# A change to a kernel

A Trainium2 kernel in raw Bass. Each change is traced through the code before it is run; then its result is given, and at the end why.

## The inputs

From the reference program:

~~~python
D_MODEL = 1024
BATCH = 1
SEQ = 256
DEPTH = 2
GRID_W = 64
CTX_LEN = 256
N_EVEN = (DEPTH + 1) // 2
N_ODD = DEPTH // 2
EPS = 1e-6
ROPE_BASE = 10000.0
BLOCK = 128
F_GROUPS = 4
F_GROUP_DIM = 128
F_WIDTH = F_GROUPS * F_GROUP_DIM
MLA_HEADS = 8
MLA_NOPE = 64
MLA_ROPE = 32
MLA_V = 64
MLA_Q_RANK = 384
MLA_KV_RANK = 256
MLA_WIDTH = MLA_HEADS * MLA_V
MLA_SCALE = 1.0 / math.sqrt(MLA_NOPE + MLA_ROPE)
EVEN_SPLITS = (F_WIDTH, F_WIDTH, MLA_Q_RANK, MLA_KV_RANK, MLA_ROPE, MLA_WIDTH)
EVEN_IN = sum(EVEN_SPLITS)
KV_COL0 = 2 * F_WIDTH + MLA_Q_RANK
KV_COL1 = KV_COL0 + MLA_KV_RANK + MLA_ROPE
EVEN_OUT = F_WIDTH + MLA_WIDTH
GQA_HEADS = 16
GQA_KV_HEADS = 4
GQA_GROUP = GQA_HEADS // GQA_KV_HEADS
GQA_HEAD_DIM = 64
WINDOW = 128
GQA_Q = GQA_HEADS * GQA_HEAD_DIM
GQA_KV = GQA_KV_HEADS * GQA_HEAD_DIM
GQA_WIDTH = GQA_Q
GQA_SCALE = 1.0 / math.sqrt(GQA_HEAD_DIM)
ODD_SPLITS = (GQA_Q, GQA_KV, GQA_KV, GQA_WIDTH)
ODD_IN = sum(ODD_SPLITS)
HEAD_DIM = 64
N_BRANCH = 4
def setup_inputs(seed=0):
    out = dict(first_inputs(seed))
    for name, value in second_inputs(seed + 1).items():
        if name != "x":
            out[name + "_2"] = value
    return out
def setup_inputs(seed=0):
    import zlib
    import numpy as np
    out = dict(_drawn_inputs(seed))
    spreads = {}
    factors = {'ctx': 3.235,
     'b_mod': 4.642,
     'norm_g': 8.0,
     'e_q_norm': 8.0,
     'e_w_qb': 4.067,
     'e_kv_norm': 8.0,
     'o_sink': 8.0,
     'b_ada_2': 3.238,
     'pool_scale_2': 24.47,
     'b_up_2': 8.0}
    for name, (base, spread) in spreads.items():
        noise = np.random.default_rng([zlib.crc32(name.encode()), seed]).standard_normal(out[name].shape)
        drawn = base * np.exp(spread * noise) if base else spread * noise
        out[name] = __import__('jax').numpy.asarray(drawn.astype(out[name].dtype))
    for name, factor in factors.items():
        out[name] = (out[name] * factor).astype(out[name].dtype)
    return out
~~~

## The kernel

This version passes the check below. Parts that the changes do not touch are left out, as marked.

~~~python
from contextlib import ExitStack
import concourse.bass as bass
from concourse import mybir
F32 = mybir.dt.float32
F32R = mybir.dt.float32r
I32 = mybir.dt.int32
ALU = mybir.AluOpType
ACT = mybir.ActivationFunctionType
AX_X = mybir.AxisListType.X
P = 128
D = 1024
KD = D // P
N = 256
TC = N // P
TALL = 2 * TC
COLS = 512
# ... lines 17 to 22 left out
FH = 4
# ... lines 24 to 47 left out
WSLOTS, WCOLS = 3, 4 * COLS
FQ_HIGH, FQ_LOW, FK_HIGH, FK_LOW = 0, 32, 64, 96
FROWS = FK_LOW + FH
def halves(*names):
    return [(name, h) for name in names for h in range(2)]
# ... lines 53 to 66 stand in the diff
              ("scale1", 2, False), ("gate0", 2, True), ("gate1", 1, True),
              ("next shift", 1, False), ("next scale", 1, False)]
PE_MODS = 2
START_ORDER = [(c, 2 * h + q) for h in range(2) for c in range(PE_MODS) for q in range(2)]
LAYER_MODS = [("g1", 1, True), ("sh2", 1, False), ("sc2", 1, False), ("g2", 1, True),
              ("next shift", 1, False), ("next scale", 1, False)]
def mod_jobs(mods, c, group):
    _, streams, rows = mods[c]
    if not rows:
        return [(("mod", c), group)]
    return [(("mod", c, v, h), group) for v in range(streams) for h in range(2)]
def first_jobs():
    lo, hi, last = (0, 1, 2, 3), (4, 5, 6, 7), (7,)
    jobs = [(("vec",), last)]
# ... lines 81 to 128 left out
def layer_jobs(last=False):
    lo, hi = (0, 1, 2, 3), (4, 5, 6, 7)
    jobs = [(("xT", t, b), hi) for t in range(TC) for b in range(2)] + [(("cols",), (7,))]
# ... lines 132 to 135 left out
    for g in range(8):
# ... lines 137 to 143 left out
        else:
            jobs += gate_jobs(g, lo)
        if g < 4:
            jobs += [(("PT", g, j), (6, 7)) for j in range(2)]
# ... lines 148 to 155 stand in the diff
        if j == 1:
            jobs += [(("down", t, h), (4 + 2 * t + h,)) for t in range(TC) for h in range(2)]
        if j == 8 and not last:
            jobs += mod_jobs(LAYER_MODS, 4, lo) + mod_jobs(LAYER_MODS, 5, lo)
# ... lines 160 to 163 left out
def place_jobs(jobs):
    turn, held, place = {}, [0] * 8, {}
    for name, group in jobs:
        n = turn.get(group, 0)
        turn[group] = n + 1
# ... lines 169 to 175 left out
LAST_PLACE, _ = place_jobs(layer_jobs(last=True))
COUNTS = {
# ... lines 178 to 184 left out
    "exponent_ready": (1, 0), "ctanh_done": (1, 0), "rotated": (0, 2), "forget_act": (0, 1), "forget_ready": (0, 1),
    "forget_zero": (2, 0), "masks_ready": (1, 0), "silu_ready": (1, 0), "split_free": (len(FIRST_SPLIT), len(SPLIT_SLABS)),
# ... lines 187 to 192 stand in the diff
        self.layer = layer
        self.last = layer == LAYERS - 1
        self.place = FIRST_PLACE if layer is None else LAST_PLACE if self.last else LAYER_PLACE
        self.mods = FIRST_MODS if layer is None else LAYER_MODS
# ... lines 197 to 200 left out
    def at(self, name, n):
        return self.of(*COUNTS[name], n)
# ... lines 203 to 205 left out
    def slab(self, name):
        n = self.slabs.index(name)
        if self.layer is None:
            return n % WSLOTS, n // WSLOTS
        s = (len(FIRST_SLABS) + n) % WSLOTS
        return s, self.of(len(FIRST_SLABS[s::WSLOTS]), len(LAYER_SLABS) // WSLOTS, n // WSLOTS)
# ... lines 212 to 225 left out
        self.eng, self.sem, self.n, self.start, self.sec = eng, sem, 0, 0, None
    def section(self, sec, per=0):
        self.sec, self.per = sec, per
        self.start, self.n = self.start + self.n, 0
    def link(self, ins):
        self.n += 1
        ins.then_inc(self.sem, 1)
        self.eng.wait_ge(self.sem, self.sec.of(self.start, self.per, self.n))
def program(nc, t, out):
    ctx = ExitStack()
    with ctx:
        def sb(name, shape, dt=F32, where=ctx):
            return where.enter_context(nc.sbuf_tensor(name, shape, dt))
        def sem(name):
            return ctx.enter_context(nc.semaphore(name))
        bank = [ctx.enter_context(nc.psum_tensor(f"bank{b}", [P, COLS], F32)) for b in range(8)]
# ... lines 242 to 245 left out
        wring = sb("weight_ring", [P, WSLOTS, WCOLS])
# ... lines 247 to 252 left out
        mcol = sb("modulation_columns", [P, 2, 2 * KD])
        mcol2 = sb("modulation_columns_2", [P, 2, KD])
        grow1 = sb("gate_row", [P, D])
# ... lines 256 to 294 left out
        def sums(sec, c, v=0):
# ... lines 296 to 351 left out
        hyb = ExitStack()
        xn = sb("xn", [P, TC, D], where=hyb)
        whigh = sb("weights_high", [P, SSLOTS, WCOLS], F32R, where=hyb)
        wlow = sb("weights_low", [P, SSLOTS, WCOLS], F32R, where=hyb)
        uhigh = sb("uT_high", [P, KD, N], F32R, where=hyb)
        ulow = sb("uT_low", [P, KD, N], F32R, where=hyb)
# ... lines 358 to 360 left out
        lrow = sb("layer_rows", [R_N, P], where=hyb)
        lcol = sb("layer_columns", [P, R_N], where=hyb)
        hcol = sb("halved_gate_bias", [P, 32], where=hyb)
        fbias = sb("forget_bias", [FH, 1], where=hyb)
# ... lines 365 to 375 stand in the diff
        term = sb("branch_terms", [P, 2, COLS], where=hyb)
        rtmp = sb("rotary_products", [P, 2, 8, 16], where=hyb)
        mlp = ExitStack()
        hhigh = sb("hidden_high", [P, 2, 4, N], F32R, where=mlp)
        hlow = sb("hidden_low", [P, 2, 4, N], F32R, where=mlp)
        mlp.close()
# ... lines 382 to 387 stand in the diff
        xflat = xn[:, :, :].rearrange("p t n -> p (t n)")
        mqk = xflat[:, 0:TC * COLS].rearrange("p (t n) -> p t n", t=TC)
# ... lines 390 to 394 left out
        w_full = [sem(f"w_full{s}") for s in range(WSLOTS)]
        w_free = [sem(f"w_free{s}") for s in range(WSLOTS)]
# ... lines 397 to 406 left out
        S = {name: sem(name) for name in COUNTS}
        def w_slab(name, h, l):
            def cut(w, c0, n, k0, kn):
                return w.rearrange("(k p) n -> p k n", p=P)[:, k0:k0 + kn, c0:c0 + n], kn, n
# ... lines 411 to 441 left out
        def w_view(sec, name, h):
            slot = sec.slab((name, h))[0]
            _, kn, n = w_slab(name, h, 0)
            return wring[:, slot, 0:kn * n].rearrange("p (k n) -> p k n", k=kn)
        def split_view(sec, name, h):
            slot = sec.split((name, h))[1]
            _, kn, n = w_slab(name, h, 0)
            rings = (whigh_o, wlow_o) if sec.layer is None else (whigh, wlow)
            return [ring[:, slot, 0:kn * n].rearrange("p (k n) -> p k n", k=kn) for ring in rings]
        def in_place_view(name, h):
            slot = Section().slab((name, h))[0]
            n = EVEN_SPLIT.index((name, h))
            _, kn, cols = w_slab(name, h, 0)
# ... lines 455 to 469 left out
        def _(sp):
            def load(sec, name, h):
                slot, before = sec.slab((name, h))
                if sec.layer is not None or before > 0:
                    sp.wait_ge(w_free[slot], before)
                src, _, _ = w_slab(name, h, sec.layer)
                sp.dma_start(w_view(sec, name, h), src).then_inc(w_full[slot], 16)
# ... lines 477 to 492 left out
        def _(pool):
            order = Order(pool, S["pool_order"])
            def mod_start(sec, c):
# ... lines 496 to 499 left out
                for v in range(sec.mods[c][1] if sec.layer is not None or c >= PE_MODS else 0):
                    order.link(pool.memset(sums(sec, c, v), 0.0))
                    pool.dma_start(sums(sec, c, v)[0:1, :], bias[c0:c0 + D].unsqueeze(0)).then_inc(acc_init[b], 16)
            def mod_chunks(sec, c, *chunks):
                w, _, c0 = mod_source(sec, c)
                for q in chunks or range(4):
                    slot, before = sec.chunk(c, q)
                    if sec.layer is not None or before > 0:
                        pool.wait_ge(m_free[slot], before)
                    pool.dma_start(mring[:, slot, :].rearrange("p (k n) -> p k n", k=2),
                                   w.rearrange("(k p) n -> p k n", p=P)[:, 2 * q:2 * q + 2, c0:c0 + D]
                                   ).then_inc(m_full[slot], 16)
# ... lines 512 to 516 left out
            def start_chunks(half):
                for n, (c, q) in enumerate(START_ORDER):
                    if q // 2 != half:
                        continue
                    w, _, c0 = mod_source(sec, c)
# ... lines 522 to 532 left out
            def tile_roots(m, tiles=(0, 2, 1, 3)):
                for k, c in enumerate(tiles):
                    inverse_root(m + k, c)
# ... lines 536 to 557 left out
            for row in (FK_HIGH, FK_LOW):
                pool.memset(fleft[row:row + FH, :].bitcast(F32), -1.0).then_inc(S["forget_zero"], 1)
                pool.wait_ge(S["forget_zero"], 1 + (row == FK_LOW))
            tile_roots(8)
            for l in range(LAYERS):
# ... lines 563 to 577 left out
                for j in range(2, 8):
# ... lines 579 to 584 left out
                    if j == 4:
                        mod_chunks(sec, 3, 1)
# ... lines 587 to 598 stand in the diff
                    tile_roots(5)
        @block.tensor
        def _(pe):
            sec = Section()
            def start(job):
                b, before = sec.bank(job, 0)
                if sec.layer is not None or before > 0:
                    pe.wait_ge(free[b], before)
                return bank[b]
# ... lines 608 to 622 left out
            def done(ins, job):
                signal(ins, full[sec.bank(job, 0)[0]])
            def copied(job):
                b, n = sec.bank(job, 1)
                pe.wait_ge(free[b], n)
# ... lines 628 to 638 left out
            def slab(name, h):
                slot, before = sec.slab((name, h))
# ... lines 641 to 646 stand in the diff
                pe.wait_ge(w_full[slot], before * 16 + 16)
                return w_view(sec, name, h)
# ... lines 649 to 655 left out
            def multiply(o, a, b, **kw):
                if isinstance(a, list):
                    return product_of_parts(o, a, b, **kw)
                return product(o, a, b, **kw)
            def cut(w, k, c0, n):
                if isinstance(w, list):
                    return [part[:, k, c0:c0 + n] for part in w]
                return w[:, k, c0:c0 + n]
# ... lines 664 to 670 left out
            def reduce_part(c, *parts):
                _, streams, rows = sec.mods[c]
                slot, before = sec.chunk(c, 3)
                pe.wait_ge(m_free[slot], before + 1)
                for v in parts or range(streams):
                    if rows:
                        for h in range(2):
                            o = start(("mod", c, v, h))
                            ins = product(o[:, :], ones, sums(sec, c, v)[:, COLS * h:COLS * h + COLS],
                                            start=True, stop=True)
                            done(ins, ("mod", c, v, h))
                    else:
                        o = start(("mod", c)) if v == 0 else bank[sec.bank(("mod", c), 0)[0]]
                        for k in range(KD):
                            ins = product(o[:, v * KD + k:v * KD + k + 1], sums(sec, c, v)[:, P * k:P * k + P],
                                            ones[:, 0:1], start=True, stop=True)
                        if v == streams - 1:
                            done(ins, ("mod", c))
                    if v == streams - 1:
                        signal(ins, S["acc_used"])
            def features_out(names, jobs, src, ntok, per, width=P, wait=lambda k: None):
                outs = [start(j) for j in jobs]
                for h in range(2):
                    w = slab(*names[h])
                    for m in range(len(jobs) * per):
                        o = outs[m // per][0:width, (m % per) * ntok:(m % per + 1) * ntok]
                        for k in range(4):
                            if m == 0:
                                wait(4 * h + k)
# ... lines 700 to 705 left out
            def tokens_out(names, jobs, src, width, c0=0, kn=4, wait=lambda k: None):
                outs = [start(j) for j in jobs]
                nh = len(names)
                for h in range(nh):
                    w = slab(*names[h])
                    for i, o in enumerate(outs):
                        for k in range(kn):
                            if i == 0:
                                wait(kn * h + k)
# ... lines 715 to 719 left out
            def tokens_out_by_tile(names, jobs, src, between=lambda i: None):
                outs = [start(j) for j in jobs]
# ... lines 722 to 735 left out
            def keep_busy(o, n):
                for _ in range(n):
                    product(o[:, 0:N], ones, kst[:, 0:N], start=True, stop=True)
            def turn(o, src, n, rows=P):
                return track(pe.transpose(o, src, ident[0:rows, 0:rows]))
# ... lines 741 to 744 left out
            def turn_x(name, src, ks, n0):
                pe.wait_ge(S["xn_ready"], sec.at("xn_ready", n0))
# ... lines 747 to 926 left out
            def turn_tile(i, outs):
                pe.wait_ge(S["xn_ready"], sec.at("xn_ready", TALL + i + 1))
                for n, o in enumerate(outs):
                    for j in range(2):
                        ins = turn(o[:, N * j + P * (i % TC):N * j + P * (i % TC) + P],
                                   xn_o[:, i, P * (2 * n + j):P * (2 * n + j) + P], P)
                    if i % TC == TC - 1:
                        done(ins, ("oxT", 4 * (i // TC) + n))
# ... lines 935 to 938 left out
            def h_split(stream):
                def wait(k):
                    if k % 2 == 0:
                        pe.wait_ge(S["u_ready"], 4 * stream + k // 2 + 1)
                return wait
            tokens_out(both("oq0"), [("oq", 0, i) for i in range(TC)], h_tokens, COLS, wait=h_split(0))
# ... lines 945 to 949 left out
            tokens_out(both("okv"), [("okv", i) for i in range(TALL)], h_tokens, COLS, wait=h_split(1))
# ... lines 951 to 1035 left out
            for l in range(LAYERS):
                sec = Section(l)
                u = lambda k: [uhigh[:, k, :], ulow[:, k, :]]
                ui = lambda k, i: [uhigh[:, k, P * i:P * i + P], ulow[:, k, P * i:P * i + P]]
                def u_split(n):
                    def wait(k):
# ... lines 1042 to 1066 stand in the diff
                    for k in ks:
                        ins = product(o[:, :], whole[:, 4 * h + k, P * tt:P * tt + P], w[:, k, :],
                                      start=(h + k == 0), stop=(h == 1 and k == 3))
                    if h == 1 and 3 in ks:
# ... lines 1071 to 1085 left out
                def both_tiles(k):
                    if k % 4 == 0:
                        pe.wait_ge(S["u_ready"], sec.at("u_ready", 3 + k // 4))
                def mixed_tile(name, parts, wait=lambda k: None):
                    outs = [start(p[0]) for p in parts]
                    for h in range(2):
                        w = slab(name, h)
                        for (job, c0, n, tok), o in zip(parts, outs):
                            for m in range(2):
                                for k in range(4):
                                    first, final = h + k == 0, h == 1 and k == 3
                                    if m == 0 and c0 == 0:
                                        wait(4 * h + k)
# ... lines 1099 to 1167 left out
                for g in range(8):
# ... lines 1169 to 1172 left out
                        tiles = [start(("S", g, j)) for j in range(2)]
# ... lines 1174 to 1204 left out
                    if g < 4:
                        for j in range(2):
                            pe.wait_ge(S["p_ready"], sec.at("p_ready", 2 * g + j + 1))
                            o = start(("PT", g, j))
                            for i in range(3):
                                ins = turn(o[:, P * i:P * i + P], prob[:, j, P * i:P * i + P], P)
                            done(ins, ("PT", g, j))
                    if g == 1:
                        reduce_part(0)
# ... lines 1214 to 1228 stand in the diff
                    if j == 1:
                        downs = {(i, h): start(("down", i, h)) for i in range(TC) for h in range(2)}
# ... lines 1231 to 1263 left out
        def _(act):
# ... lines 1265 to 1267 left out
            def ready(job):
                b, n = sec.bank(job, 1)
                act.wait_ge(full[b], n)
                return bank[b]
            def release(ins, job):
                ins.then_inc(free[sec.bank(job, 0)[0]], 1)
# ... lines 1274 to 1284 left out
            act.activation(masks[:, 2, :], window, ACT.Copy).then_inc(S["masks_ready"], 1)
            with nc.allow_non_contiguous_dma(reason="256 positions, one to a partition"):
                act.dma_start(posi[:, :], t["positions_2"].rearrange("o (t p) -> p (o t)", p=P)).then_inc(pos_in, 16)
            def copied(job):
                b, n = sec.bank(job, 1)
                act.wait_ge(free[b], n)
            def high_part(name, h):
                slot, before = sec.slab((name, h))
                n, s = sec.split((name, h))
                act.wait_ge(w_full[slot], before * 16 + 16)
                if sec.layer is not None or n >= SSLOTS:
                    act.wait_ge(S["split_free"], sec.at("split_free", n + 1 - SSLOTS))
                _, kn, cols = w_slab(name, h, 0)
                ring = whigh_o if sec.layer is None else whigh
                c0 = 0
                if (name, h) in IN_PIECES:
                    c0 = kn * cols // 2
                    act.activation(ring[:, s, 0:c0], wring[:, slot, 0:c0], ACT.Copy).then_inc(S["piece_high"], 1)
                act.activation(ring[:, s, c0:kn * cols], wring[:, slot, c0:kn * cols], ACT.Copy
                               ).then_inc(S["high_ready"], 1)
            def high(*names):
                for name in names:
                    for h in range(2):
                        high_part(name, h)
            copied(("vec",))
            act.activation(ctanh[:, :], vcol[:, 0:24], ACT.Tanh, scale=0.5).then_inc(S["ctanh_done"], 1)
            def modulate_stream(v):
                for n in range(4 * v, 4 * v + 4):
                    o = ready(("oxT", n))
                    if n >= 2:
                        act.wait_ge(S["u_ready"], n - 1)
# ... lines 1316 to 1321 left out
            def tanh_tile(job, last_but_one, dst):
# ... lines 1323 to 1325 left out
                act.activation(dst, o[:, :], ACT.Tanh, scale=0.5).then_inc(S["tanh_done"], 1)
            def gate_rows(c, dst, scale=1.0, parts=(0,)):
                for v in parts:
                    for h in range(2):
                        o = ready(("mod", c, v, h))
                        ins = act.activation(dst[v][:, COLS * h:COLS * h + COLS], o[:, :], ACT.Copy, scale=scale)
                        release(ins, ("mod", c, v, h))
            def copy_out(job, dst, src, scale=1.0):
                release(act.activation(dst, src, ACT.Copy, scale=scale), job)
            def high_e(name, h):
                slot, before = sec.slab((name, h))
                n = EVEN_SPLIT.index((name, h))
                act.wait_ge(w_full[slot], before * 16 + 16)
# ... lines 1339 to 1440 left out
            for i in range(TALL):
                o = ready(("okv", i))
                if i < TC:
                    act.activation(ov[:, i, :], o[:, GKV * HD:2 * GKV * HD], ACT.Copy).then_inc(S["okv_act"], 1)
# ... lines 1445 to 1456 left out
            for p in range(GPAIRS + 1):
                b = p % 2
                for j in range(2):
                    if p < GPAIRS:
# ... lines 1461 to 1468 left out
                        act.activation(esink[:, b, TC * j:TC * j + TC], negmax[:, b, TC * j:TC * j + TC], ACT.Exp,
                                       bias=sink[:, 0, h:h + 1]).then_inc(S["exp_done"], 1)
# ... lines 1471 to 1514 left out
            copied(("mod", 7))
# ... lines 1516 to 1529 stand in the diff
                            load_biases(l)
                high("in0")
                if l == 0:
                    load_pools(l)
# ... lines 1534 to 1547 stand in the diff
                    o = ready(job)
                    for m in range(2):
                        ins = act.activation(dst[:, m, :], o[:, N * m:N * m + N], ACT.Identity,
                                             bias=lcol[:, row + m:row + m + 1])
# ... lines 1552 to 1573 left out
                if l == 0:
# ... lines 1575 to 1577 left out
                    act.activation(fright[FQ_LOW:FQ_LOW + FH, :, :], selh, ACT.Copy).then_inc(S["sel_ready"], 1)
                act.activation(forget[:, 3, :], forget[:, 2, :], ACT.Ln, bias=1.0).then_inc(S["forget_act"], 1)
                def gate_tanh(j):
                    for i in range(2):
# ... lines 1582 to 1586 left out
                        for m in range(2):
                            c = 4 * j + 2 * i + m
# ... lines 1589 to 1594 stand in the diff
                            o = ready(("S", g, j))
                            act.wait_ge(S["max_ready"], sec.at("max_ready", 2 * g + j + 1))
                            for i in range(TC):
                                c, n = P * i, P * (i + 1)
# ... lines 1599 to 1604 stand in the diff
                    else:
                        high_part("o0", 0)
                        gate_tanh(7)
                        high_part("o0", 1)
                    if g < 4:
                        for j in range(2):
                            o = ready(("PT", g, j))
# ... lines 1612 to 1626 stand in the diff
                            c = R_UP + 4 * j + 2 * i + m
                            ins = act.activation(hdn[:, j % 2, 2 * i + m, :], o[:, N * m:N * m + N], ACT.Relu,
                                                 bias=lcol[:, c:c + 1])
                        release(ins, ("up", j, i))
# ... lines 1631 to 1637 left out
        def _(dve):
# ... lines 1639 to 1642 left out
            def ready(job):
                b, n = sec.bank(job, 1)
                dve.wait_ge(full[b], n)
                return bank[b]
            def release(ins, job):
                ins.then_inc(free[sec.bank(job, 0)[0]], 1)
            def copied(job):
                b, n = sec.bank(job, 1)
                dve.wait_ge(free[b], n)
            def gemv(c, q):
                b = c % 2
                _, streams, _ = sec.mods[c]
                slot, before = sec.chunk(c, q)
                dve.wait_ge(m_full[slot], before * 16 + 16)
# ... lines 1657 to 1660 left out
                for k in range(2):
                    for v in range(streams):
# ... lines 1663 to 1666 left out
                        if k == 1 and v == streams - 1:
                            ins.then_inc(m_free[slot], 1)
                            dve.wait_ge(m_free[slot], before + 1)
# ... lines 1670 to 1687 left out
            def mod_columns(c, dst, scale, gains=None):
                _, streams, _ = sec.mods[c]
                o = ready(("mod", c))
                for v in range(streams):
                    src, d = o[:, KD * v:KD * v + KD], dst[:, scale, KD * v:KD * v + KD]
                    if not scale:
                        ins = dve.tensor_copy(d, src)
                    elif gains is None:
                        ins = dve.tensor_scalar(d, src, 1.0, None, ALU.add)
                    else:
                        ins = dve.scalar_tensor_tensor(out=d, in0=src, scalar=1.0, in1=gains, op0=ALU.add,
                                                       op1=ALU.mult)
                release(ins, ("mod", c))
            def start_columns(c, h):
                o = ready(("mod", c, h))
                cols = mcol[:, c, :].rearrange("p (v k) -> p v k", v=2)[:, :, 4 * h:4 * h + 4]
# ... lines 1704 to 1771 left out
            def statistics_again(i):
                for h in range(2):
                    ins = dve.bn_stats(stat[:, 2 + i, 6 * h:6 * h + 6], x[:, i, COLS * h:COLS * h + COLS])
                link(ins)
                variance(2 + i, False, LN_EPS)
            def normal(i, m):
                y = inverse(m, 2 + i)
                dve.tensor_scalar(xn[:, i, :], x[:, i, :], mv[:, 2 + i, 0:1], y, ALU.subtract, ALU.mult
                                  ).then_inc(S["xn_ready"], 1)
            def low(name, *parts):
                for h in parts or range(2):
                    slot, _ = sec.slab((name, h))
                    n, s = sec.split((name, h))
                    _, kn, cols = w_slab(name, h, 0)
                    hi, lo = (whigh_o, wlow_o) if sec.layer is None else (whigh, wlow)
                    c0 = 0
                    if (name, h) in IN_PIECES:
                        c0 = kn * cols // 2
                        dve.wait_ge(S["piece_high"], sec.at("piece_high", IN_PIECES.index((name, h)) + 1))
                        dve.tensor_tensor(lo[:, s, 0:c0], wring[:, slot, 0:c0], hi[:, s, 0:c0].bitcast(F32),
                                          ALU.subtract).then_inc(S["piece_low"], 1)
                    dve.wait_ge(S["high_ready"], sec.at("high_ready", n + 1))
                    dve.tensor_tensor(lo[:, s, c0:kn * cols], wring[:, slot, c0:kn * cols],
                                      hi[:, s, c0:kn * cols].bitcast(F32), ALU.subtract
                                      ).then_inc(w_free[slot], 1)
# ... lines 1797 to 1825 left out
                release(dve.tensor_copy(whole_e[:, k, :], o[:, :]), ("xT", k))
# ... lines 1827 to 1910 left out
                    dve.tensor_reduce(negmax[:, b, 2:4], ready(("S", h, 2))[:, :].rearrange("p (i n) -> p i n", i=2),
                                      AX_X, ALU.max, negate=True).then_inc(S["max_ready"], 1)
# ... lines 1913 to 1953 left out
                dve.tensor_scalar(xn_o[:, i, :], x[:, i, :], y, None, ALU.mult).then_inc(S["xn_ready"], 1)
            def split_stream(v):
                for n in range(4 * v, 4 * v + 4):
# ... lines 1957 to 1959 left out
                    dve.tensor_tensor(lo, whole_o(n), hi.bitcast(F32), ALU.subtract).then_inc(S["u_ready"], 1)
# ... lines 1961 to 2064 left out
            for l in range(LAYERS):
                sec = Section(l)
                order.section(sec)
                def split_u(i):
# ... lines 2069 to 2080 stand in the diff
                    o = ready(job)
                    ins = dve.tensor_tensor(dst, o[:, 0:nt * n].rearrange("p (t n) -> p t n", t=nt),
# ... lines 2083 to 2157 left out
                def gate_products(j):
                    for i in range(2):
# ... lines 2160 to 2167 left out
                            if j > 2:
                                dve.wait_ge(S["merged"], sec.at("merged", n - 5))
# ... lines 2170 to 2175 stand in the diff
                        for j in range(2):
                            o = ready(("S", g, j))
# ... lines 2178 to 2185 left out
                    if 1 <= g <= 4:
                        a = g - 1
# ... lines 2188 to 2193 stand in the diff
                        low("o0", 0)
                        copied(("gate", 7, 1))
# ... lines 2196 to 2202 left out
                            chunk += 1
                low("o0", 1)
# ... lines 2205 to 2211 stand in the diff
                def centred(i):
                    link(dve.scalar_tensor_tensor(out=x[:, i, :], in0=x[:, i, :], scalar=mv[:, i, 0:1],
                                                  in1=lnrow[:, 0, :], op0=ALU.subtract, op1=ALU.mult))
                def scaled(i, m):
                    y = inverse(m, i)
# ... lines 2217 to 2236 stand in the diff
                        link(halves_of_tile("down", 0, h))
# ... lines 2238 to 2243 left out
                    link(halves_of_tile("down", 1, 0))
                    normal(0, m + 1)
                    link(halves_of_tile("down", 1, 1))
                    variance(1, False, LN_EPS)
                    centred(1)
                    scaled(1, m + 2).then_inc(S["x_out"], 1)
                    dve.wait_ge(S["x_out"], sec.at("x_out", 1))
# ... lines 2251 to 2269 stand in the diff
                    link(dve.tensor_copy(hi, hid))
                    dve.tensor_tensor(lo, hid, hi.bitcast(F32), ALU.subtract).then_inc(S["hdn_ready"], 1)
# ... lines 2272 to 2279 left out
                    link(halves_of_tile("down", 0, h))
                variance(0, False, LN_EPS)
                centred(0)
                link(halves_of_tile("down", 1, 0))
                scaled(0, 5).then_inc(S["tile_out"], 1)
                link(halves_of_tile("down", 1, 1))
                variance(1, False, LN_EPS)
                centred(1)
                scaled(1, 6).then_inc(S["tile_out"], 1)
# ... lines 2289 to 2317 left out
    tok, src = np.arange(N)[None, :], np.arange(N)[:, None]
# ... lines 2319 to 2343 left out
~~~

## The check

Each version is built for the chip and then run in the instruction-level simulator with its race detector on. The run must end, and the outputs must be finite and agree with the reference within bounds. A version can fail by a data race, a semaphore race, a deadlock, NaN or inf, wrong values, a read of memory that it has not written, or a refusal by the build. The simulator fills memory that was never written with NaN and refuses most reads of bytes that still belong to an earlier tile.

## Change 1, to the kernel above

~~~diff
--- before.py
+++ after.py
@@ -53,14 +53,14 @@
 FIRST_SLABS = (halves("fin", "fgate", "qa", "kva", "mgate", "qb") + [("kvb", 0)]
                + halves("eout0", "eout1", "oq0", "oq1", "okv", "og0", "og1", "oout0", "oout1"))
 LAYER_SLABS = (halves("in2", "in0", "in1", "in3", "in4", "forget")
-               + [s for j in range(8) for s in halves(f"gate{j}") + [(f"branch{j}", 0)]]
-               + halves("o0", "o1", "up0") + [s for j in range(1, 8) for s in halves(f"up{j}", f"down{j - 1}")]
+               + [s for j in range(8) for s in halves(f"gate{j}") + [("up0", j - 5)] * (j in (5, 6)) + [(f"branch{j}", 0)]]
+               + halves("o0", "o1") + [s for j in range(1, 8) for s in halves(f"up{j}", f"down{j - 1}")]
                + halves("down7"))
 assert len(LAYER_SLABS) % WSLOTS == 0
 SSLOTS = 2
 IN_PIECES = [("o1", 1), ("down7", 1)]
 EVEN_SPLIT = halves("fin", "fgate", "qa", "kva", "mgate")
-SPLIT_SLABS = [s for s in LAYER_SLABS if s[0][:6] != "branch" and s[0] != "in2"]
+SPLIT_SLABS = [s for s in LAYER_SLABS if s[0][:6] != "branch" and s[0] not in ("in2", "up0")]
 FIRST_SPLIT = halves("oq0", "oq1", "okv", "og0", "og1")
 assert len(SPLIT_SLABS) % SSLOTS == len(FIRST_SPLIT) % SSLOTS == 0
 FIRST_MODS = [("shift0", 2, False), ("scale0", 2, False), ("shift1", 2, False),
@@ -148,8 +148,9 @@
         if g == 1:
             jobs += mod_jobs(LAYER_MODS, 0, lo)
     jobs += [(("o", h, t), lo) for h in range(2) for t in range(TC)]
-    jobs += mod_jobs(LAYER_MODS, 1, lo) + mod_jobs(LAYER_MODS, 2, lo)
-    jobs += [(("x2T", i), hi) for i in range(4)] + mod_jobs(LAYER_MODS, 3, lo)
+    jobs += mod_jobs(LAYER_MODS, 1, (4,)) + mod_jobs(LAYER_MODS, 2, (5,))
+    jobs += [(("x2T", t, b), (4 + 2 * t + b,)) for t in range(TC) for b in range(2)] + mod_jobs(LAYER_MODS, 3, lo)
+    jobs += [(("upt", t), (4 + t,)) for t in range(TC)]
     for j in range(9):
         if j < 8:
             jobs += [(("up", j, i), lo) for i in range(2)]
@@ -187,6 +188,7 @@
     "piece_high": (0, len(IN_PIECES)), "piece_low": (0, len(IN_PIECES)),
     "high_ready": (len(FIRST_SPLIT), len(SPLIT_SLABS)), "u_ready": (KD, 12),
     "var_ready": (11, 8), "root_ready": (11, 8), "ctx_squares": (1, 0), "tile_out": (0, 0), "conv_ready": (0, 1), "merged": (0, 12), "sel_ready": (0, 1), "norm1": (0, 1), "hdn_ready": (0, 8),
+    "late_high": (0, 2),
 }
 class Section:
     def __init__(self, layer=None):
@@ -365,11 +367,15 @@
         wpool = sb("pool_weights", [P, 2, P], where=hyb)
         conv = sb("conv_v", [P, 2, N + 2], where=hyb)
         pooled = sb("pooledT", [P, 2, N], where=hyb)
+        fright = sb("forget_of_keys", [P, FH, N], F32R, where=hyb)
+        fleft = sb("forget_of_queries", [P, N], F32R, where=hyb)
+        late = ExitStack()
+        late_high = sb("late_weights_high", [P, WCOLS], F32R, where=late)
+        late_low = sb("late_weights_low", [P, WCOLS], F32R, where=late)
+        late.close()
         qT = sb("qT", [P, 4, N], where=hyb)
         kT = sb("kT", [P, 4, N], where=hyb)
         vr = sb("v", [P, TC, 8, HD], where=hyb)
-        fright = sb("forget_of_keys", [P, FH, N], F32R, where=hyb)
-        fleft = sb("forget_of_queries", [P, N], F32R, where=hyb)
         prob = sb("prob", [P, 2, 3 * P], where=hyb)
         probT = sb("probT", [P, 2, 3 * P], where=hyb)
         tanhg = sb("gate_tanh", [P, 2, COLS], where=hyb)
@@ -382,6 +388,8 @@
         kH = sb("hybrid_constants", [P, KH_SEL], where=hyb)
         forget = sb("forget", [FH, 4, N], where=hyb)
         hyb.close()
+        up_parts = [[v[:, :, :, :].rearrange("p b k n -> p (b k n)") for v in (hhigh, hlow)],
+                    [v[:, :] for v in (late_high, late_low)]]
         chh, cc = (term[:, i, :].rearrange("p (m n) -> p m n", m=2) for i in range(2))
         whole = merged
         hdn = merged[:, :, :].rearrange("p (b i) n -> p b i n", b=2)
@@ -587,12 +595,12 @@
                     if j == 5:
                         mod_chunks(sec, 3, 2, 3)
                 if sec.last:
-                    tile_roots(1, range(4))
+                    tile_roots(1)
                     inverse_root(5, 0)
                     inverse_root(6, 1)
                 else:
                     mod_chunks(sec, 4, 0, 1)
-                    tile_roots(1, range(4))
+                    tile_roots(1)
                     mod_start(sec, 4)
                     mod_chunks(sec, 4, 2, 3)
                     mod_part(sec, 5)
@@ -641,6 +649,9 @@
                 if is_in_place(name, h):
                     pe.wait_ge(S["even_low"], EVEN_SPLIT.index((name, h)) + 1)
                     return in_place_view(name, h)
+                if name == "up0":
+                    pe.wait_ge(w_free[slot], before + 1)
+                    return [v.rearrange("p (k n) -> p k n", k=4) for v in up_parts[h]]
                 if is_split(name, h):
                     pe.wait_ge(w_free[slot], before + 1)
                     return split_view(sec, name, h)
@@ -1042,25 +1053,13 @@
                         if k % 2 == 0:
                             pe.wait_ge(S["u_ready"], sec.at("u_ready", 4 * n + k // 2 + 1))
                     return wait
-                def turn_xn(name, n0, between):
-                    outs = [start((name, i)) for i in range(4)]
-                    for tt in range(TC):
-                        pe.wait_ge(S["xn_ready"], sec.at("xn_ready", n0 + tt + 1))
-                        for i, o in enumerate(outs):
-                            for j in range(2):
-                                ins = turn(o[:, N * j + P * tt:N * j + P * tt + P],
-                                           xn[:, tt, P * (2 * i + j):P * (2 * i + j) + P], P)
-                            if tt == TC - 1:
-                                done(ins, (name, i))
-                        if tt == 0:
-                            between()
-                def turn_tile(tt):
-                    pe.wait_ge(S["xn_ready"], sec.at("xn_ready", tt + 1))
+                def turn_tile(tt, name="xT", n0=0):
+                    pe.wait_ge(S["xn_ready"], sec.at("xn_ready", n0 + tt + 1))
                     for b in range(2):
-                        o = start(("xT", tt, b))
+                        o = start((name, tt, b))
                         for n in range(4):
                             ins = turn(o[:, P * n:P * n + P], xn[:, tt, P * (4 * b + n):P * (4 * b + n) + P], P)
-                        done(ins, ("xT", tt, b))
+                        done(ins, (name, tt, b))
                 def first_tile(o, tt, h, ks=range(4)):
                     w = slab("in2", h)
                     copied(("xT", tt, h))
@@ -1214,15 +1213,43 @@
                 tokens_out(both("o0"), [("o", 0, i) for i in range(TC)], ui, COLS, wait=u_split(1))
                 tokens_out_by_tile(both("o1"), [("o", 1, i) for i in range(TC)], ui)
                 reduce_part(1)
-                keep_busy(start(("x2T", 0)), 3)
                 reduce_part(2)
-                keep_busy(start(("x2T", 0)), 3)
-                turn_xn("x2T", TC, between=lambda: reduce_part(3))
-                keep_busy(start(("up", 0, 0)), 4)
+                keep_busy(start(("x2T", 0, 0)), 2)
+                turn_tile(0, "x2T", TC)
+                reduce_part(3)
+                keep_busy(start(("x2T", 1, 0)), 10)
+                def up_of_tile(o, tt, ks):
+                    for k in ks:
+                        if k % 4 == 0:
+                            pe.wait_ge(S["u_ready"], sec.at("u_ready", 8 + 2 * tt + k // 4 + 1))
+                        ins = multiply(o[:, :], ui(k, tt), cut(slab("up0", k // 4), k % 4, 0, COLS),
+                                       start=(k == 0), stop=(k == KD - 1))
+                    if KD - 1 in ks:
+                        done(ins, ("upt", tt))
+                def turn_up(outs, tt):
+                    copied(("upt", tt))
+                    for i, o in enumerate(outs):
+                        for m in range(2):
+                            ins = turn(o[:, N * m + P * tt:N * m + P * tt + P],
+                                       tanhg[:, tt, P * (2 * i + m):P * (2 * i + m) + P], P)
+                        if tt == TC - 1:
+                            done(ins, ("up", 0, i))
+                o = start(("upt", 0))
+                up_of_tile(o, 0, range(6))
+                turn_tile(1, "x2T", TC)
+                up_of_tile(o, 0, range(6, KD))
+                o = start(("upt", 1))
+                up_of_tile(o, 1, range(4))
+                firsts_up = [start(("up", 0, i)) for i in range(2)]
+                turn_up(firsts_up, 0)
+                up_of_tile(o, 1, range(4, KD))
+                def finish_first(k):
+                    if k == 4:
+                        turn_up(firsts_up, 1)
                 for j in range(9):
-                    if j < 8:
+                    if 1 <= j < 8:
                         features_out(both(f"up{j}"), [("up", j, 0), ("up", j, 1)], u, N, 2,
-                                     wait=u_split(2) if j == 0 else lambda k: None)
+                                     wait=finish_first if j == 1 else lambda k: None)
                     if j == 8 and not sec.last:
                         reduce_part(4)
                         reduce_part(5)
@@ -1516,14 +1543,16 @@
             for l in range(LAYERS):
                 sec = Section(l)
                 order.section(sec)
-                for tt in range(TC):
+                def modulate_tile(name, tt, cols):
                     for b in range(2):
-                        o = ready(("xT", tt, b))
+                        o = ready((name, tt, b))
                         for n in range(4):
                             k = 4 * b + n
                             ins = act.activation(whole[:, k, P * tt:P * tt + P], o[:, P * n:P * n + P], ACT.Identity,
-                                                 bias=mcol[:, 0, k:k + 1], scale=mcol[:, 1, k:k + 1])
-                        release(ins, ("xT", tt, b))
+                                                 bias=cols[:, 0, k:k + 1], scale=cols[:, 1, k:k + 1])
+                        release(ins, (name, tt, b))
+                for tt in range(TC):
+                    modulate_tile("xT", tt, mcol)
                     if tt == 0:
                         act.wait_ge(S["x_out"], sec.at("x_out", 0))
                         if l == 0:
@@ -1534,14 +1563,6 @@
                 else:
                     load_pool_matrices()
                 load_norm(l, 1)
-                def modulate_u(name, cols):
-                    for i in range(4):
-                        o = ready((name, i))
-                        for j in range(2):
-                            k = 2 * i + j
-                            ins = act.activation(whole[:, k, :], o[:, N * j:N * j + N], ACT.Identity,
-                                                 bias=cols[:, 0, k:k + 1], scale=cols[:, 1, k:k + 1])
-                        release(ins, (name, i))
                 high("in1")
                 act.wait_ge(S["cols_ready"], sec.at("cols_ready", 1))
                 def add_columns(job, dst, row):
@@ -1589,6 +1610,11 @@
                             ins = act.activation(tanhg[:, i, N * m:N * m + N], o[:, N * m:N * m + N], ACT.Tanh,
                                                  bias=hcol[:, c:c + 1], scale=0.5)
                         release(ins, ("gate", j, i))
+                def high_late(h):
+                    slot, before = sec.slab(("up0", h))
+                    copied(("PV", 3))
+                    act.wait_ge(w_full[slot], before * 16 + 16)
+                    act.activation(up_parts[h][0], wring[:, slot, :], ACT.Copy).then_inc(S["late_high"], 1)
                 for g in range(8):
                     if g < 4:
                         for j in range(2):
@@ -1599,6 +1625,8 @@
                                 ins = act.activation(prob[:, j, c:c + n], o[:, c:c + n], ACT.Exp,
                                                      bias=negmax[:, j, i:i + 1], accum_out=esum[:, j, i:i + 1])
                             release(ins, ("S", g, j))
+                    if g in (5, 6):
+                        high_late(g - 5)
                     if g < 7:
                         high(f"gate{g + 1}")
                         gate_tanh(g)
@@ -1612,15 +1640,20 @@
                             copy_out(("PT", g, j), probT[:, j, :], o[:, 0:3 * P])
                     if g == 1:
                         gate_rows(0, [grow1], scale=0.5)
-                high("o1", "up0")
+                high("o1", "up1")
+                copied(("mod", 1))
+                copied(("mod", 2))
+                modulate_tile("x2T", 0, mcol2)
+                copied(("o", 1, 1))
+                gate_rows(3, [grow1])
                 act.wait_ge(S["norm1"], sec.at("norm1", 1))
                 load_norm(l, 2)
-                copied(("mod", 1))
-                copied(("mod", 2))
-                modulate_u("x2T", mcol2)
-                gate_rows(3, [grow1])
+                modulate_tile("x2T", 1, mcol2)
+                for tt in range(TC):
+                    copy_out(("upt", tt), tanhg[:, tt, :], ready(("upt", tt))[:, :])
                 for j in range(8):
-                    high(f"down{j - 1}" if j > 0 else "up1")
+                    if j > 0:
+                        high(f"down{j - 1}")
                     for i in range(2):
                         o = ready(("up", j, i))
                         for m in range(2):
@@ -2069,12 +2102,14 @@
                     src, hi, lo = (v[:, 2 * i:2 * i + 2, :] for v in (whole, uhigh, ulow))
                     link(dve.tensor_copy(hi, src))
                     dve.tensor_tensor(lo, src, hi.bitcast(F32), ALU.subtract).then_inc(S["u_ready"], 1)
+                def split_block(name, tt, b):
+                    copied((name, tt, b))
+                    src, hi, lo = (v[:, 4 * b:4 * b + 4, P * tt:P * tt + P] for v in (whole, uhigh, ulow))
+                    link(dve.tensor_copy(hi, src))
+                    dve.tensor_tensor(lo, src, hi.bitcast(F32), ALU.subtract).then_inc(S["u_ready"], 1)
                 for tt in range(TC):
                     for b in range(2):
-                        copied(("xT", tt, b))
-                        src, hi, lo = (v[:, 4 * b:4 * b + 4, P * tt:P * tt + P] for v in (whole, uhigh, ulow))
-                        link(dve.tensor_copy(hi, src))
-                        dve.tensor_tensor(lo, src, hi.bitcast(F32), ALU.subtract).then_inc(S["u_ready"], 1)
+                        split_block("xT", tt, b)
                 low("in0")
                 dve.wait_ge(bias_in, l * (16 * 4) + 16 * 4)
                 def add_rows(job, dst, b0, nt, n):
@@ -2170,6 +2205,11 @@
                         ins = dve.scalar_tensor_tensor(out=dst, in0=tanhg[:, i, :], scalar=1.0, in1=o[:, :],
                                                        op0=ALU.add, op1=ALU.mult)
                         release(ins, ("prod", j, i))
+                def low_late(h):
+                    slot, _ = sec.slab(("up0", h))
+                    hi, lo = up_parts[h]
+                    dve.wait_ge(S["late_high"], sec.at("late_high", h + 1))
+                    dve.tensor_tensor(lo, wring[:, slot, :], hi.bitcast(F32), ALU.subtract).then_inc(w_free[slot], 1)
                 chunk = 2
                 for g in range(8):
                     if g < 4:
@@ -2188,6 +2228,8 @@
                         o = ready(("PV", a))
                         ins = dve.tensor_copy(yT[:, 2 + a // 2, a % 2, :], o[:, 0:N])
                         release(ins, ("PV", a))
+                    if g in (5, 6):
+                        low_late(g - 5)
                     if g < 7:
                         low(f"gate{g + 1}")
                     else:
@@ -2205,7 +2247,7 @@
                 for i in range(2, 4):
                     dve.wait_ge(S["merged"], sec.at("merged", 8 + i + 1))
                     split_u(i)
-                low("o1")
+                low("o1", 0)
                 def halves_of_tile(job, i, h):
                     cols = slice(COLS * h, COLS * h + COLS)
                     return half_out((job, h, i) if job == "o" else (job, i, h), i, h, grow1, xn[:, i, cols], ALPHA)
@@ -2217,20 +2259,23 @@
                     return dve.scalar_tensor_tensor(out=x[:, i, :], in0=x[:, i, :], scalar=y, in1=lnrow[:, 1, :],
                                                     op0=ALU.mult, op1=ALU.add)
                 def residual_of_mixed(m):
+                    link(halves_of_tile("o", 1, 0))
                     link(halves_of_tile("o", 0, 1))
                     variance(0, False, LN_EPS)
                     centred(0)
+                    link(scaled(0, m))
+                    statistics_again(0)
+                    mod_columns(1, mcol2, 0)
+                    mod_columns(2, mcol2, 1)
                     link(halves_of_tile("o", 1, 1))
                     variance(1, False, LN_EPS)
-                    link(scaled(0, m))
-                    statistics_again(0)
+                    normal(0, m + 1)
                     centred(1)
-                    normal(0, m + 2)
-                    scaled(1, m + 1).then_inc(S["norm1"], 1)
+                    scaled(1, m + 2).then_inc(S["norm1"], 1)
                     dve.wait_ge(S["norm1"], sec.at("norm1", 1))
+                    split_block("x2T", 0, 0)
                     statistics_again(1)
-                    mod_columns(1, mcol2, 0)
-                    mod_columns(2, mcol2, 1)
+                    split_block("x2T", 0, 1)
                     normal(1, m + 3)
                 def residual_of_mlp(m):
                     for h in range(2):
@@ -2251,19 +2296,18 @@
                     statistics_again(1)
                     normal(1, m + 3)
                 copied(("mod", 0, 0, 1))
-                for i in range(TC):
-                    link(halves_of_tile("o", i, 0))
+                link(halves_of_tile("o", 0, 0))
+                low("o1", 1)
                 dve.wait_ge(ln_in, l * 64 + 32)
                 residual_of_mixed(1)
-                low("up0", 0)
-                for i in range(4):
-                    copied(("x2T", i))
-                    split_u(i)
-                low("up0", 1)
+                for b in range(2):
+                    split_block("x2T", 1, b)
+                low("up1")
                 for j in range(8):
                     if not sec.last:
                         gemv(4 + j // 4, j % 4)
-                    low(f"down{j - 1}" if j > 0 else "up1")
+                    if j > 0:
+                        low(f"down{j - 1}")
                     copied(("up", j, 1))
                     hid, hi, lo = (v[:, j % 2, :, :] for v in (hdn, hhigh, hlow))
                     link(dve.tensor_tensor(hid, hid, hid, ALU.mult))
~~~

### Trace

1. Hunks in order.
   - Slab lists: `up0` halves move behind `gate5` and `gate6`, and leave `SPLIT_SLABS`.
   - Jobs: `mod` 1 and 2 go to banks 4 and 5, `x2T` is keyed (t, b) on banks 4 to 7, and new `upt` goes on banks 4 and 5.
   - New counter `late_high` (0, 2).
   - SBUF: `fright` and `fleft` move before `qT`; `late_high`/`late_low` overlay what follows; `up_parts` also reuses `hhigh`/`hlow`.
   - Pool: `tile_roots(1)` takes tiles 0, 2, 1, 3.
   - PE: `slab` gets an `up0` case, `turn_xn` goes, and up0 is computed by token tile and turned back.
   - ACT: `modulate_tile`, `high_late`, `upt` copies into `tanhg`.
   - DVE: `split_block`, `low_late`, reordered residual.

2. Counts. `SPLIT_SLABS` was 10+16+4+16+16 = 62 and is now 60, while `FIRST_SPLIT` is 10; both are even. `LAYER_SLABS` keeps its length. On ACT the split order is o0, o1, up1, then `down0` at j=1. On DVE it is `low("o1", 0)`, `low("o1", 1)`, `low("up1")`, `down0`. Both agree with the list. The tail that loads up2 onward is left out; j=0 alone lost its `up1`, which moved ahead of the loop.

3. Can the three-slot ring deadlock? Let gate5_0 have slot s: gate5_1 s+1, up0_0 s+2, branch5 s, gate6_0 s+1, gate6_1 s+2, up0_1 s, branch6 s+1, gate7_0 s+2, gate7_1 s. gate6_1 needs up0_0 freed; ACT runs `high_late(0)` before `high("gate6")`, and DVE runs `low_late(0)` before `low("gate6")`. up0_1 needs branch5 freed. In the old list branch6 stood ahead of gate7 in the load queue and needed the slot of branch5, so the point by which branch5 had to be consumed for `high("gate7")` at g=6 is the same. Each up0 half gives `w_free[slot]` exactly one increment, from `low_late`, and PE waits for `before + 1`. No cycle.

4. What lies under the late buffers? Each is 8 KiB, 16 KiB together. From that base lie qT 4 KiB, kT 4 KiB, v 4 KiB, prob 3 KiB and the first 1 KiB of probT: exactly 16 KiB, so `tanhg` is untouched. `fright` and `fleft`, whose constant rows are set once, now lie below. Does anything still read the overlaid bytes? `high_late` does `copied(("PV", 3))`; PV 3 is the last product from v and probT, its release follows PE completion, and prob and qT/kT reads precede it. DVE released PV 3 at g=4 itself and waits `late_high`. Closed.

5. What lies under `hhigh`/`hlow`? `kH` and `forget` are allocated after `mlp.close()`, so they share the base. The first write moves from the MLP to g=5. Printed uses of `forget` feed the scores, which precede PV 3. Readers of `kH` are left out. No printed line reads either at g ≥ 5.

6. Moving `fleft` down 12 KiB: Pool's `memset(fleft[row:row + FH, :]...)` runs before the layer loop, and `hyb` memory is shared with first-phase buffers. The preceding waits and those buffers' addresses are left out, so this stays a residual risk.

7. Banks. Bank 4: mod1, x2T(0,0), upt0, down(0,0). Bank 5: mod2, x2T(0,1), upt1, down(0,1). Banks 6 and 7: x2T(1,b), then down(1,h). PE issues `reduce_part(1)`, `reduce_part(2)`, `turn_tile(0)`, `reduce_part(3)`, upt0, `turn_tile(1)`, upt1 in list order on every bank, each through `start`. `keep_busy` into bank 6 follows `start(("x2T", 1, 0))`, and the turns overwrite it. In `lo`, four `o` jobs are followed by two of mod3, two of up0, then two of up1, which reuse mod3's banks after `gate_rows(3)`. The bank × quadrant rule of the Trainium skill's PSUM page is met through these waits.

8. Residual and roots. DVE variances come as 0, 2 (`statistics_again(0)`), 1, 3. Pool gives m=1 to tile 0, 2 to tile 2, 3 to tile 1, 4 to tile 3. DVE asks `scaled(0, 1)`, `normal(0, 2)` with tile 2, `scaled(1, 3)`, `normal(1, 4)` with tile 3. They match. Same-engine read-after-write needs a semaphore by the VectorE page: `scaled(0)` is linked before `statistics_again(0)`, `centred` links, and `norm1` is waited for before `statistics_again(1)`.

9. `split_block("x2T", 0, 0)` overwrites `uhigh` that o1 reads. DVE has by then consumed `halves_of_tile("o", 1, 1)`, whose full count comes from the last o1 matmul. ACT overwrites `whole`, which is merged, after `copied(("mod", 1))`, released by DVE after the merged splits. `gate_rows(3, [grow1])` waits `copied(("o", 1, 1))`, the last DVE use of the old row. Closed.

10. u_ready: blocks give 9 to 12. `up_of_tile` with tt=0 waits 9 and 10, with tt=1 11 and 12. Cycle? Tile 0 k<6 needs ACT's tile 0 and DVE's two splits, issued before `normal(1)`; PE then needs `normal(1)` for `turn_tile(1)`. PE's `turn_up(0)` needs ACT's copy of upt0, which ACT does after modulating tile 1; PE has turned tile 1 by then. `turn_up(1)` sits at k=4 of up1; DVE did `low("up1")` before waiting on `("up", 0, 1)`. No cycle.

11. Values: `ui(k, tt)` is stationary, the [128, 512] weights move, giving token-major rows; `turn_up` puts feature block 2i+m at `N*m + P*tt`, which Relu reads as `o[:, N*m:N*m+N]`. The `up_parts` views are 2048 columns, split by k=4 into 512. ACT and DVE write them as F32R.

12. `hhigh[:, 0]` is rewritten by DVE at j=0 after `copied(("up", 0, 1))`, which follows both `upt` products; so PE has finished reading `up_parts[0]`. `tanhg` is rewritten after DVE's mod release, past `gate_products(7)`.

13. Weighing: no printed line yields a fault. The riskiest new access is the late buffers over v, prob and probT, closed by `copied(("PV", 3))`. What remains is the unseen first-phase aliasing of `fleft` and late readers of `kH`, either of which could be a race. A pass is expected.

Verdict before the run: it passes the check (chance of passing: 75 in 100).

### Result

The version passed the check. It also gave the right result on a Trainium2 chip.

## Why change 1 passed

A near version deadlocked:

~~~text
DeadlockException: Deadlock detected!
simulate(): machine quiescent with 8 timeline(s) still parked — deadlock:
  Core 0: ACT waits for SP, SP waits for PE, PE waits for ACT.
  Core 0: ACT is stuck at I-9693 (EventSemaphore, just before kernel.py:1330): w_full0 (Sem100) is 336 and must be >= 352. SP I-181 (DMACopy, kernel.py:484) would add 16, but SP is stuck at it; 37 more instructions would add to it.
  Core 0: SP is stuck at I-181 (DMACopy, kernel.py:484): w_free0 (Sem103) is 20 and must be >= 21. PE I-4334 (Matmult, kernel.py:623) would add 1, but comes 1 instruction after I-4333, where PE is stuck; 38 more instructions would add to it.
[cut]
~~~

From that version to this one:

~~~diff
--- before.py
+++ after.py
@@ -54,5 +54,5 @@
                + halves("eout0", "eout1", "oq0", "oq1", "okv", "og0", "og1", "oout0", "oout1"))
 LAYER_SLABS = (halves("in2", "in0", "in1", "in3", "in4", "forget")
-               + [s for j in range(8) for s in [("up0", j - 6)] * (j >= 6) + halves(f"gate{j}") + [(f"branch{j}", 0)]]
+               + [s for j in range(8) for s in halves(f"gate{j}") + [("up0", j - 5)] * (j in (5, 6)) + [(f"branch{j}", 0)]]
                + halves("o0", "o1") + [s for j in range(1, 8) for s in halves(f"up{j}", f"down{j - 1}")]
                + halves("down7"))
~~~

The easiest place to break was the order of slabs in the three-slot ring. On ACT, `high(f"gate{g + 1}")` comes before `gate_tanh(g)`, so the load of gate6 must not wait for branch5. The line that keeps this right is `halves(f"gate{j}") + [("up0", j - 5)] * (j in (5, 6)) + [(f"branch{j}", 0)]`. With twelve slabs first and three per gate, gate5 has places 27 and 28, `("up0", 0)` 29, branch5 30 and gate6 31 and 32. Place 32 reuses the slot of place 29, which `low_late(0)` frees on DVE ahead of `low("gate6")`.

The near version placed up0 ahead of gate6, so branch5 had 29, up0 30 and gate6 again 31 and 32. The numbers fit: `FIRST_SLABS` has 31 slabs, 11 of them in slot 0, and in the first layer 11 + 32 // 3 = 21, the value that `w_free0` must reach. `w_full0` must reach 21 * 16 + 16 = 352. The stuck load is thus the second half of gate6, and the missing increment, on a PE `Matmult`, is the one that frees the slot of branch5. PE waited for ACT, likely for a result of `gate_tanh(5)`, which stands behind the blocked `high("gate6")`.

The trace in hindsight. The forecast was right. Step 3 decided it: its slots put gate6_1 behind up0_0, freed by DVE, and up0_1 behind branch5 at g=6, after `gate_tanh(5)`. The near version's message confirms that this order is what matters. The recount holds: 62 to 60 split slabs, 16 KiB of overlay, `u_ready` 9 to 12, roots 0, 2, 1, 3. Steps 5 and 6 rested on left-out lines, the late readers of `kH` and the first-phase memory under `fleft`; the result settles both doubts, for the simulator's race detector and for the output of the chip run. Step 3 also leaned on the unprinted branch product.

To carry over. When slabs are inserted in the load list of a ring, recompute for each load which slab last held its slot and which engine frees it. Then check that this freeing does not depend on work that stands behind the load's own consumer on its queue.
